# A change to a kernel

A Trainium2 kernel in Tile. Each change is traced through the code before it is run; then its result is given, and at the end why.

## The inputs

From the reference program:

~~~python
D_MODEL = 1024
BATCH = 1
SEQ = 1024
DEPTH = 2
N_META = 16
D_MIX = 1024
FOURIER_HEADS = 4
FOURIER_HEAD_DIM = 64
D_FOURIER = FOURIER_HEADS * FOURIER_HEAD_DIM
POOL_WINDOWS = (2, 4, 8, 16)
N_POOL_GROUPS = 4
POOL_GROUP_DIM = 64
D_POOL = N_POOL_GROUPS * POOL_GROUP_DIM
MLA_HEADS = 4
QK_NOPE_DIM = 128
QK_ROPE_DIM = 64
V_HEAD_DIM = 128
D_ATTN = MLA_HEADS * V_HEAD_DIM
Q_LORA_RANK = 384
KV_LORA_RANK = 256
ROPE_THETA = 10000.0
QUERY_BLOCK = 128
NORM_EPS = 1e-6
IN_SIZES = (D_FOURIER, D_FOURIER, D_POOL, D_POOL, Q_LORA_RANK, KV_LORA_RANK, QK_ROPE_DIM, D_ATTN)
D_IN = 2 * D_FOURIER + 2 * D_POOL + Q_LORA_RANK + KV_LORA_RANK + QK_ROPE_DIM + D_ATTN
kernel_name = "hymba_fnet_pool_mla_encoder"
_drawn_inputs = setup_inputs
def setup_inputs(seed: int = 0) -> dict:
    key = jax.random.key(seed)
    ks = jax.random.split(key, 13)
    f32 = jnp.float32
    nrm = lambda k, shape, fan: jax.random.normal(k, shape, f32) * (fan ** -0.5)
    return {
        "x": jax.random.normal(ks[0], (BATCH, SEQ, D_MODEL), f32),
        "meta_tokens": jax.random.normal(ks[1], (N_META, D_MODEL), f32),
        "norm_w": 1.0 + 0.02 * jax.random.normal(ks[2], (DEPTH, D_MODEL), f32),
        "w_in": nrm(ks[3], (DEPTH, D_MODEL, D_IN), D_MODEL),
        "fourier_w": nrm(ks[4], (DEPTH, FOURIER_HEADS, FOURIER_HEAD_DIM, FOURIER_HEAD_DIM), FOURIER_HEAD_DIM),
        "pool_w": nrm(ks[5], (DEPTH, N_POOL_GROUPS, POOL_GROUP_DIM, POOL_GROUP_DIM), POOL_GROUP_DIM),
        "pool_scale": 1.0 + 0.02 * jax.random.normal(ks[6], (DEPTH, D_POOL), f32),
        "q_norm_w": 1.0 + 0.02 * jax.random.normal(ks[7], (DEPTH, Q_LORA_RANK), f32),
        "w_uq": nrm(ks[8], (DEPTH, Q_LORA_RANK, MLA_HEADS * (QK_NOPE_DIM + QK_ROPE_DIM)), Q_LORA_RANK),
        "kv_norm_w": 1.0 + 0.02 * jax.random.normal(ks[9], (DEPTH, KV_LORA_RANK), f32),
        "w_ukv": nrm(ks[10], (DEPTH, KV_LORA_RANK, MLA_HEADS * (QK_NOPE_DIM + V_HEAD_DIM)), KV_LORA_RANK),
        "w_out": nrm(ks[11], (DEPTH, D_MIX, D_MODEL), D_MIX),
        "final_norm_w": 1.0 + 0.02 * jax.random.normal(ks[12], (D_MODEL,), f32),
    }
def setup_inputs(seed=0):
    import zlib
    import numpy as np
    out = dict(_drawn_inputs(seed))
    spreads = {}
    factors = {'norm_w': 4.224,
     'pool_scale': 7.785,
     'q_norm_w': 8.0,
     'kv_norm_w': 8.0,
     'final_norm_w': 2.888}
    for name, (base, spread) in spreads.items():
        noise = np.random.default_rng([zlib.crc32(name.encode()), seed]).standard_normal(out[name].shape)
        drawn = base * np.exp(spread * noise) if base else spread * noise
        out[name] = __import__('jax').numpy.asarray(drawn.astype(out[name].dtype))
    for name, factor in factors.items():
        out[name] = (out[name] * factor).astype(out[name].dtype)
    return out
~~~

## The kernel

This version passes the check below. Parts that the changes do not touch are left out, as marked.

~~~python
import math
from contextlib import ExitStack
import concourse.bass as bass
import concourse.tile as tile
from concourse import mybir
from concourse.masks import make_identity
from concourse._compat import with_exitstack
F32 = mybir.dt.float32
F32R = mybir.dt.float32r
AF = mybir.ActivationFunctionType
ALU = mybir.AluOpType
AX = mybir.AxisListType
P = 128
L = 1040
META = 16
DEPTH = 2
D = 1024
KC = D // P
HEADS = 4
EPS = 1e-6
SCALE = 192.0 ** -0.5
NF = 262
COL = dict(f=0, fg=256, p=512, pg=768, cq=1024, ckv=1408, kr=1664, ag=1728)
FULL = [(0, 348), (348, 348), (696, 344)]
REAL = [(0, 512), (512, 512)]
V_NORM, V_PS, V_Q, V_KV, V_FIN = 0, 16, 20, 26, 30
NVEC = 38
def fp(ap):
    return ap.bitcast(F32)
@with_exitstack
def hymba_encoder(ctx: ExitStack, tc: tile.TileContext, ht, win, wkr, vecs, fw, pw, wuq, wuk, wuv,
                  wout, cos_t, sin_t, dft_t, feat_t, fix_t, out):
    nc = tc.nc
    ctr = [0]
    def nm(s):
        ctr[0] += 1
        return f"{s}_{ctr[0]}"
    const = ctx.enter_context(tc.tile_pool(name="const", bufs=1))
    sl_pool = ctx.enter_context(tc.tile_pool(name="slabs", bufs=NSLAB))
    w_pool = ctx.enter_context(tc.tile_pool(name="weights", bufs=7))
    k2_pool = ctx.enter_context(tc.tile_pool(name="mid", bufs=NMID))
    sm_pool = ctx.enter_context(tc.tile_pool(name="small", bufs=4))
    psum = ctx.enter_context(tc.tile_pool(name="psum", bufs=6, space=bass.MemoryType.PSUM))
    dram = ctx.enter_context(tc.tile_pool(name="scratch", bufs=1, space=bass.MemoryType.DRAM))
    def slab(name, dt=F32, shape=(P, 1056)):
        return sl_pool.tile(list(shape), dt, tag="slab", name=nm(name))
    def mid(name, shape, dt=F32R):
        return k2_pool.tile(list(shape), dt, tag="mid", name=nm(name))
    def small(name, shape, bufs=4):
        return sm_pool.tile(list(shape), F32, tag=name, name=nm(name), bufs=bufs)
    def bank(tag="mm"):
        return psum.tile([P, 512], F32, tag=tag, name=nm(tag), bufs=NMM if tag == "mm" else 8 - NMM)
    def mm(o, a, b, first, last):
        nc.tensor.matmul(o, a, b, start=first, stop=last)
    def mm3(o, wh, wl, xh, xl, first, last):
        mm(o, wh, xh, first, False)
        mm(o, wh, xl, False, False)
        mm(o, wl, xh, False, last)
    def hilo(hi, lo, src):
        nc.scalar.copy(hi, src)
        nc.vector.tensor_tensor(lo, src, fp(hi), ALU.subtract)
    wide = const.tile([P, 512], F32R, name="ones")
    nc.vector.memset(fp(wide), 1.0)
    ones = wide[:, 0:P]
    warm = bank("t")
    for _ in range(NWARM):
        mm(warm, ones, wide, True, True)
    del warm
    ident = const.tile([P, P], F32, name="ident")
    make_identity(nc, ident)
    vec = const.tile([P, NVEC], F32, name="vec")
    fix = const.tile([P, 2, 16], F32, name="fix")
    turn = const.tile([P, 2], F32, name="turn")
    iv = ident[:, 0:96].rearrange("p (a t c) -> p t a c", a=3, t=2)
    def col(base, i):
        return vec[:, base + i:base + i + 1]
    jobs = []
    for l in range(DEPTH):
        for name in ("ckv", "kr", "p", "pg", "f", "fg", "ag", "cq"):
            if name == "kr":
                for hf in range(2):
                    jobs.append(("kr", wkr[l, :, 4 * hf:4 * hf + 4, :], 4, 64))
                continue
            halves = [(t, hf) for t in range({"ag": 4, "cq": 3}.get(name, 2)) for hf in range(2)]
            if l == 0 and name == "ckv":
                halves = [(0, 0), (1, 0), (0, 1), (1, 1)]
            for t, hf in halves:
# ... lines 88 to 100 left out
    raw, split = {}, {}
    pos = [0, 0, 0]
    def w_load(upto):
        while pos[0] < min(upto, len(jobs)):
            kind, src, k, m = jobs[pos[0]]
            t = w_pool.tile([P, k, m], F32, tag="raw", name=nm("wraw"), bufs=3)
            nc.sync.dma_start(t, src)
            raw[pos[0]] = t
            pos[0] += 1
    def w_split(upto):
        while pos[1] < min(upto, len(jobs)):
            i = pos[1]
            kind, src, k, m = jobs[i]
            r = raw.pop(i)
            if kind == "kr":
                t = w_pool.tile([P, k, 2 * m], F32R, tag="whl", name=nm("whl"))
                hilo(t[:, :, 0:m], t[:, :, m:2 * m], r)
                split[i] = (t, None)
            elif kind == "pair":
                t = slab("wp", F32R, (P, 2, k, m))
                hilo(t[:, 0], t[:, 1], r)
                split[i] = (t[:, 0], t[:, 1])
            else:
                hi = w_pool.tile([P, k, m], F32R, tag="whl", name=nm("whi"))
                lo = w_pool.tile([P, k, m], F32R, tag="whl", name=nm("wlo"))
                hilo(hi, lo, r)
                split[i] = (hi, lo)
            pos[1] += 1
    def w_get():
        i = pos[2]
        ahead = i + 1
        while ahead < min(i + 3, len(jobs)) and jobs[ahead][0] != "pair":
            ahead += 1
        w_load(ahead)
        w_split(ahead)
        w_load(ahead + 2)
        pos[2] += 1
        return split.pop(i)
    def inv_rms(ssq, n, count, eps_row=None, alloc=None, mul=1.0, more=()):
        alloc = alloc or slab
        v, y, t = alloc("v"), alloc("y"), alloc("nt")
        if n > 512:
            sh, sl = alloc("sh", F32R), alloc("sl", F32R)
            hilo(sh[:, :n], sl[:, :n], ssq[:, :n])
        for c0, m in (FULL if n == L else REAL if n == L - META else [(0, n)]):
            b = bank("t")
            if n > 512:
                mm(b[:, :m], ones, sh[:, c0:c0 + m], True, False)
                mm(b[:, :m], ones, sl[:, c0:c0 + m], False, True)
            else:
                parts = [ssq] + list(more)
                for i, q in enumerate(parts):
                    mm(b[:, :m], fp(ones), q[:, c0:c0 + m], i == 0, i == len(parts) - 1)
            if eps_row is None:
                nc.vector.tensor_scalar(v[:, c0:c0 + m], b[:, :m], 1.0 / count, EPS, ALU.mult, ALU.add)
            else:
                nc.vector.scalar_tensor_tensor(v[:, c0:c0 + m], b[:, :m], 1.0 / count, eps_row[:, c0:c0 + m],
                                               ALU.mult, ALU.add)
        nc.scalar.activation(y[:, :n], v[:, :n], AF.Abs_reciprocal_sqrt)
        nc.scalar.activation(t[:, :n], y[:, :n], AF.Square)
        nc.vector.scalar_tensor_tensor(t[:, :n], t[:, :n], -0.5 * mul, v[:, :n], ALU.mult, ALU.mult)
        nc.vector.scalar_tensor_tensor(y[:, :n], t[:, :n], 1.5 * mul, y[:, :n], ALU.add, ALU.mult)
        return v, y
    def add_square(acc, x, n):
        q = slab("sq")
        nc.scalar.activation(q[:, :n], x[:, :n], AF.Square)
        if acc is None:
            return q
        nc.vector.tensor_tensor(acc[:, :n], acc[:, :n], q[:, :n], ALU.add)
        return acc
    def norm_in(l, k, hh, hl, h):
        w = col(V_NORM, 8 * l + k)
        nc.scalar.activation(hh, h, AF.Copy, scale=w)
        nc.vector.scalar_tensor_tensor(hl, h, w, fp(hh), ALU.mult, ALU.subtract)
    h1_d = dram.tile([KC, P, L], F32, name="h1_d")
    part_d = [dram.tile([KC, P, L], F32, name=f"part_d{l}") for l in range(DEPTH)]
    gate_d = [dram.tile([HEADS, P, L], F32, name=f"gate_d{l}") for l in range(DEPTH)]
# ... lines 178 to 180 left out
    for i in range(2):
        kind, src, k, m = jobs[i]
        first.append((src, w_pool.tile([P, k, m], F32, tag="raw", name=nm("wraw"), bufs=3),
                      w_pool.tile([P, k, m], F32R, tag="whl", name=nm("whi")),
                      w_pool.tile([P, k, m], F32R, tag="whl", name=nm("wlo"))))
    def first_load(i, ks):
        src, r, hi, lo = first[i]
        nc.sync.dma_start(r[:, ks], src[:, ks])
    def first_split(i, ks):
        src, r, hi, lo = first[i]
        hilo(hi[:, ks], lo[:, ks], r[:, ks])
    for k in range(KC):
        h = slab("h")
        if k == 0:
            first_load(0, slice(0, 1))
        for c0, n in (FULL if k == 0 else [(0, L)]):
            nc.sync.dma_start(h[:, c0:c0 + n], ht[k, :, c0:c0 + n])
            if k == 0 and c0 == 0:
                first_load(1, slice(0, 1))
        if k == 1:
            first_load(0, slice(1, 4))
            first_load(1, slice(1, 4))
            pos[0] = 2
        hs.append(h)
        if k == 3:
            w_load(3)
    for k in range(KC):
        hh, hl = slab("hh", F32R), slab("hl", F32R)
        if k == 0:
            first_split(0, slice(0, 1))
        for c0, n in (FULL if k == 0 else [(0, L)]):
            norm_in(0, k, hh[:, c0:c0 + n], hl[:, c0:c0 + n], hs[k][:, c0:c0 + n])
            if k == 0 and c0 == 0:
                first_split(1, slice(0, 1))
        HH.append((hh, hl))
        if k == 0:
            for src, r, hi, lo in first:
                nc.gpsimd.tensor_copy(hi[:, 1, 0:1], fp(hh[:, 1000:1001]))
            first_split(0, slice(1, 4))
            first_split(1, slice(1, 4))
            for i in range(2):
                split[i] = first[i][2:]
            pos[1] = 2
            del first
    for h in hs:
        ssq = add_square(ssq, h, L)
    hs = []
    nc.sync.dma_start(fix, fix_t)
    for l in range(DEPTH):
        off = 0 if l == 0 else META
        NQ = L - off
        CQ = FULL if l == 0 else REAL
        h_src = ht if l == 0 else h1_d
        def in_tile(chunks, o0, evac):
            bs = [bank() for _ in chunks]
            for hf in range(2):
                hi, lo = w_get()
                for (c0, n), b in zip(chunks, bs):
                    for kk in range(4):
# ... lines 240 to 245 left out
            for (c0, n), b in zip(chunks, bs):
                evac(b[:, :n], c0, n)
        def run(gen):
            for _ in gen:
                pass
        def raw_tile(chunks, o0):
            z = slab("z")
            return z, in_tile(chunks, o0, lambda b, c0, n: nc.scalar.copy(z[:, c0:c0 + n], b))
        def scaled_tile(chunks, o0, shift=0, fn=None):
            z = slab("u")
            def evac(b, c0, n):
                o = z[:, shift + c0:shift + c0 + n]
                nc.vector.tensor_tensor(o, b, R[:, o0 + c0:o0 + c0 + n], ALU.mult)
                if fn is not None:
                    nc.scalar.activation(o, o, fn)
            return z, in_tile(chunks, o0, evac)
        def tile_now(pair):
            run(pair[1])
            return pair[0]
        zk = []
        if l == 0:
            zk = [slab("z"), slab("z")]
            bs = [[bank() for _ in FULL] for _ in range(2)]
            for hf in range(2):
                ws = [w_get(), w_get()]
# ... lines 271 to 276 left out
            for z, bt in zip(zk, bs):
                for (c0, n), b in zip(FULL, bt):
                    nc.scalar.copy(z[:, c0:c0 + n], b[:, :n])
            del ws, bs
            vh, R = inv_rms(ssq, L, D)
        else:
            zk.append(tile_now(raw_tile(FULL, 0)))
            vh, R = inv_rms(ssq, L, D)
            zk.append(tile_now(raw_tile(FULL, 0)))
        er = slab("er")
        nc.vector.tensor_scalar(er[:, :L], vh[:, :L], EPS, None, ALU.mult)
        s = add_square(add_square(None, zk[0], L), zk[1], L)
        del vh, ssq
        kz = slab("kz")
        ktmp = slab("ktmp")
        bs = [bank() for _ in FULL]
        for hf in range(2):
            t, _ = w_get()
            for ci, (c0, n) in enumerate(FULL):
                for kk in range(4):
                    k = 4 * hf + kk
                    b = bs[ci]
                    if k == 0:
                        mm(b[:, :n], t[:, kk, :], HH[k][0][:, c0:c0 + n], True, False)
                    mm(b[0:64, :n], t[:, kk, 0:64], HH[k][1][:, c0:c0 + n], False, False)
                    if k > 0:
                        mm(b[:, :n], t[:, kk, :], HH[k][0][:, c0:c0 + n], False, k == KC - 1)
        for (c0, n), b in zip(FULL, bs):
# ... lines 305 to 315 left out
        def normed(z, s, n, count, wbase, er_ap, mul=1.0):
            _, rr = inv_rms(s, n, count, er_ap, mul=mul)
            for i, zz in enumerate(z):
                nc.vector.scalar_tensor_tensor(zz[:, :n], zz[:, :n], col(wbase, i), rr[:, :n], ALU.mult, ALU.mult)
        def parts_of(z, n):
            res = []
            for zz in z:
                hi, lo = slab("ch", F32R), slab("cl", F32R)
                hilo(hi[:, :n], lo[:, :n], zz[:, :n])
                res.append((hi, lo))
            return res
# ... lines 327 to 372 left out
        MIX = [None] * 4
        def split_mix(i, m):
            hi, lo = slab("mh", F32R), slab("ml", F32R)
            hilo(hi[:, :NQ], lo[:, :NQ], m[:, :NQ])
            MIX[i] = (hi, lo)
        def pool_mix(j):
            m = slab("pm")
            hi, lo = yp[j]
            for c0, n in CQ:
                b = bank()
                mm3(b[:, :n], pwh[:, j, :], pwl[:, j, :], hi[:, off + c0:off + c0 + n], lo[:, off + c0:off + c0 + n],
                    True, True)
                nc.vector.scalar_tensor_tensor(m[:, c0:c0 + n], b[:, :n], col(V_PS, 2 * l + j), PG[j][:, c0:c0 + n],
                                               ALU.mult, ALU.mult)
            split_mix(2 + j, m)
            yp[j] = PG[j] = None
        FH = []
# ... lines 390 to 403 left out
        PG.append(tile_now(scaled_tile(CQ, off, fn=AF.Silu)))
        yp.append(windows(0))
        PG.append(tile_now(scaled_tile(CQ, off, fn=AF.Silu)))
# ... lines 407 to 411 left out
        FG = [tile_now(scaled_tile(CQ, off, fn=AF.Silu))]
# ... lines 413 to 423 left out
        for part in range(2):
# ... lines 425 to 429 left out
        FG.append(tile_now(scaled_tile(CQ, off, fn=AF.Silu)))
        Y = [slab("y0"), slab("y1")]
# ... lines 432 to 524 left out
        for t in range(3):
# ... lines 526 to 528 left out
            if t == 0:
                CK = parts_of(zk, L)
                del zk
            if t == 1:
                KRH, KRL = slab("krh", F32R), slab("krl", F32R)
                hilo(KRH[:, :L], KRL[:, :L], ka[:, :L])
                del ka
        del HH, z
        def nope(src, kc, chunks, name):
            hi, lo = slab(name + "h", F32R), slab(name + "l", F32R)
            wh, wl = w_get()
            for c0, n in chunks:
                b = bank()
                for k in range(kc):
                    mm3(b[:, :n], wh[:, k, :], wl[:, k, :], src[k][0][:, c0:c0 + n], src[k][1][:, c0:c0 + n],
                        k == 0, k == kc - 1)
                hilo(hi[:, c0:c0 + n], lo[:, c0:c0 + n], b[:, :n])
            return hi, lo
        KN = [nope(CK, 2, FULL, "kn") for _ in range(HEADS)]
        for o in range(KC):
# ... lines 549 to 559 left out
            if o == 0:
                normed(zq, s, NQ, 384, V_Q + 3 * l, er[:, off:off + NQ], SCALE)
                del s, er
            if o == 3:
                CQN = parts_of(zq, NQ)
                del zq
        del MIX
        cs, sn = slab("cos"), slab("sin")
        nc.sync.dma_start(cs[:, :NQ], cos_t[:, off:off + NQ])
# ... lines 569 to 571 left out
        w1, w2 = w_get(), w_get()
        for c0, n in CQ:
            r = slice(c0, c0 + n)
            b1, b2 = bank(), bank()
            for b, (wh, wl) in ((b1, w1), (b2, w2)):
                for k in range(3):
                    mm3(b[:, :n], wh[:, k, :], wl[:, k, :], CQN[k][0][:, r], CQN[k][1][:, r], k == 0, k == 2)
            nc.vector.tensor_tensor(q1[:, r], b1[:, :n], cs[:, r], ALU.mult)
            nc.vector.tensor_tensor(tb[:, r], b1[:, :n], sn[:, r], ALU.mult)
            nc.vector.tensor_tensor(ta[:, r], b2[:, :n], sn[:, r], ALU.mult)
            nc.vector.tensor_tensor(q2[:, r], b2[:, :n], cs[:, r], ALU.mult)
        nc.vector.tensor_tensor(q1[:, :NQ], q1[:, :NQ], ta[:, :NQ], ALU.subtract)
        nc.vector.tensor_tensor(q2[:, :NQ], q2[:, :NQ], tb[:, :NQ], ALU.add)
        del ta, tb, cs, sn
        parts = []
        for q in (q1, q2):
            hi, lo = slab("qrh", F32R), slab("qrl", F32R)
            hilo(hi[:, :NQ], lo[:, :NQ], q[:, :NQ])
            parts += [hi, lo]
        del q1, q2, q, hi, lo
        QR = []
        for h in range(HEADS):
            t = slab("qr", F32R)
            for i, src in enumerate(parts):
                nc.sync.dma_start(fp(t[32 * i:32 * i + 32, :NQ]), fp(src[32 * h:32 * h + 32, :NQ]))
            QR.append(t)
        del parts, src, t
        crh = const.tile([P, 2, 96], F32R, name=nm("crh"), tag="crh")
        crl = const.tile([P, 2, 96], F32R, name=nm("crl"), tag="crl")
        for i, t in enumerate((crh, crl)):
            for k in range(2):
                for r in range(0, 96, 16):
                    nc.vector.tensor_copy(t[:, k, r:r + 16], fp(CK[k][i][:, 1024:1040]))
        wv = [w_get() for _ in range(2)]
        VV = []
        vr = [const.tile([96, 512], F32R, name=nm("vr"), tag=f"vr{t}") for t in range(2)]
# ... lines 608 to 610 left out
        for c in range(9):
            b = bank()
            m = 96 if c == 8 else P
            for k in range(2):
# ... lines 615 to 619 left out
            if c == 8:
                for t in range(2):
                    nc.scalar.activation(vr[t], b[0:96, :], AF.Copy, scale=turn[0:96, t:t + 1])
                    nc.vector.scalar_tensor_tensor(vr[t][64:96, :], b[64:96, :], turn[64:96, t:t + 1],
                                                   fp(vr[t][64:96, :]), ALU.mult, ALU.subtract)
            else:
                v = slab("v", F32R, (P, 2, 512))
                hilo(v[:, 0, :], v[:, 1, :], b)
                VV.append(v)
        del CK, wv
        QN = [nope(CQN, 3, CQ, "qn") for _ in range(2)]
        groups = [(h, g, [256 * g, 256 * g + P]) for h in range(HEADS) for g in range(4)]
        def scores(h, c):
            qs = slice(c, c + P)
            (qh, ql), (kh, kl) = QN[h], KN[h]
            mx = small("mx", [P, 4])
            bs = []
            for i, (c0, n) in enumerate(FULL):
                ks = slice(c0, c0 + n)
                o = bank()[:, :n]
                mm(o, qh[:, qs], kh[:, ks], True, False)
                mm(o, qh[:, qs], kl[:, ks], False, False)
                mm(o, ql[:, qs], kh[:, ks], False, False)
                mm(o, QR[h][:, qs], KRH[:, ks], False, False)
                mm(o, QR[h][:, qs], KRL[:, ks], False, True)
                nc.vector.tensor_reduce(mx[:, i:i + 1], o, AX.X, ALU.max)
                bs.append(o)
            nc.vector.tensor_reduce(mx[:, 3:4], mx[:, 0:3], AX.X, ALU.max, negate=True)
            return P, mx, bs
        def rest_parts():
            q3, qr3 = mid("q3", [P, 4, P]), mid("qr3", [P, 64])
            nc.gpsimd.memset(fp(q3), 0.0)
            for h in range(HEADS):
                r = slice(16 * h, 16 * h + 16)
                nc.gpsimd.tensor_copy(q3[:, h, 16 * h:16 * h + 16], fp(QN[h][0][:, 1024:1040]))
                nc.gpsimd.tensor_copy(q3[:, h, 64 + 16 * h:80 + 16 * h], fp(QN[h][1][:, 1024:1040]))
                nc.gpsimd.tensor_copy(qr3[:, r], fp(QR[h][:, 1024:1040]))
            return q3, qr3
        def scores_rest(parts):
            q3, qr3 = parts
            mx = small("mx", [P, 4])
            s3, bs = slab("s3"), []
            for i, (c0, n) in enumerate(FULL):
                ks = slice(c0, c0 + n)
                b = bank()
                o, s = b[0:64, :n], s3[0:64, ks]
                for h in range(HEADS):
                    if h == 0:
                        mm(b[:, :n], q3[:, h, :], KN[h][0][:, ks], True, False)
                    mm(o, q3[:, h, 0:64], KN[h][1][:, ks], False, False)
                mm(o, qr3, KRH[:, ks], False, False)
                mm(o, qr3, KRL[:, ks], False, False)
                for h in range(1, HEADS):
                    mm(b[:, :n], q3[:, h, :], KN[h][0][:, ks], False, h == HEADS - 1)
                nc.scalar.copy(s, b[64:128, :n])
                nc.vector.tensor_tensor(s, o, s, ALU.add)
                nc.vector.tensor_reduce(mx[0:64, i:i + 1], s, AX.X, ALU.max)
                bs.append(s)
            nc.vector.tensor_reduce(mx[0:64, 3:4], mx[0:64, 0:3], AX.X, ALU.max, negate=True)
            return 64, mx, bs, s3
        def transposes_rest(p):
            t3 = sm_pool.tile([P, 2, 8, 64], F32R, tag="t3", name=nm("t3"), bufs=1)
            r3 = sm_pool.tile([16, 2, 64], F32R, tag="r3", name=nm("r3"), bufs=1)
            b = bank("t")
            bv = b.rearrange("p (a c) -> p a c", a=8)
            for kc in range(8):
                nc.tensor.transpose(bv[:, kc, :], p[0:64, kc * P:(kc + 1) * P], ident[0:64, 0:64])
            hilo(t3[:, 0], t3[:, 1], bv)
            b = bank("t")
            nc.tensor.transpose(b[0:16, 0:64], p[0:64, 1024:1040], ident[0:64, 0:64])
            hilo(r3[:, 0, :], r3[:, 1, :], b[0:16, 0:64])
            return t3, r3
        def soft(sc, rem=None):
            m, mx, bs, *own = sc
            p = own[0] if own else slab("p")
            sums = small("sums", [P, 4])
            for i, (c0, n) in enumerate(FULL):
                nc.scalar.activation(p[0:m, c0:c0 + n], bs[i], AF.Exp, bias=mx[0:m, 3:4],
                                     accum_out=sums[0:m, i:i + 1])
            nc.vector.tensor_reduce(sums[0:m, 3:4], sums[0:m, 0:3], AX.X, ALU.add)
            nc.vector.reciprocal(sums[0:m, 3:4], sums[0:m, 3:4])
            if rem is None:
                nc.vector.tensor_scalar(p[0:m, :L], p[0:m, :L], sums[0:m, 3:4], None, ALU.mult)
            else:
                nc.scalar.activation(rem, p[:, 1024:1040], AF.Copy, scale=sums[:, 3:4])
                nc.vector.tensor_scalar(p[:, :1024], p[:, :1024], sums[:, 3:4], None, ALU.mult)
            return p
        def transposes(grp, which):
            h, g, rem, ps, pt = grp
            extra = l == 0 and g == 3
            hr = slice(16 * h, 16 * h + 16)
            for kp in which:
                b = bank("t")
                if kp == 4:
                    nc.tensor.transpose(b[0:32, 0:P], rem, ident)
                    pr = sm_pool.tile([96, P], F32R, tag="pr", name=nm("pr"), bufs=2)
                    nc.scalar.copy(pr[0:32, :], b[0:32, 0:P])
                    nc.scalar.copy(pr[64:96, :], fp(pr[0:32, :]))
                    nc.vector.tensor_tensor(pr[32:64, :], b[0:32, 0:P], fp(pr[0:32, :]), ALU.subtract)
                    pt[4] = [pr]
                    if extra:
                        pe_ = sm_pool.tile([96, 16], F32R, tag="pe", name=nm("pe"), bufs=1)
                        nc.gpsimd.memset(fp(pe_), 0.0)
                        for r, i in ((0, 0), (32, 1), (64, 0)):
                            nc.gpsimd.tensor_copy(pe_[r:r + 16, :], fp(rest[1][:, i, hr]))
                        pt[4].append(pe_)
                    continue
                hi, lo = mid("pth", [P, 2, 272]), mid("ptl", [P, 2, 272])
                bv = b.rearrange("p (a c) -> p a c", a=2)
                for a in range(2):
                    kc = 2 * kp + a
                    for t in range(2):
                        nc.tensor.transpose(bv[:, a, t * P:(t + 1) * P], ps[t][:, kc * P:(kc + 1) * P], ident)
                hilo(hi[:, :, 0:256], lo[:, :, 0:256], bv)
                if extra:
                    for i, t in enumerate((hi, lo)):
                        nc.gpsimd.tensor_copy(t[:, :, 256:272], fp(rest[0][:, i, 2 * kp:2 * kp + 2, hr]))
                pt[kp] = (hi, lo)
        gate, mixa, WP = {}, {}, []
        def values(grp):
            h, g, _, _, pt = grp
            c = 256 * g
            n = min(256 if l or g < 3 else 272, NQ - c)
            if h not in mixa:
                mixa[h] = (slab("mah", F32R), slab("mal", F32R))
            b = bank()
            vs = slice(h * P, h * P + P)
            for kc in range(8):
                ph, pl = pt[kc // 2][0][:, kc % 2, 0:n], pt[kc // 2][1][:, kc % 2, 0:n]
                mm(b[:, :n], VV[kc][:, 0, vs], ph, kc == 0, False)
                mm(b[:, :n], VV[kc][:, 0, vs], pl, False, False)
                mm(b[:, :n], VV[kc][:, 1, vs], ph, False, False)
            mm(b[:, 0:P], vr[0][:, vs], pt[4][0], False, False)
            if n > 256:
                mm(b[:, 256:n], vr[0][:, vs], pt[4][1], False, False)
            mm(b[:, P:256], vr[1][:, vs], pt[4][0], False, True)
            m = small("om", [P, 272], 2)
            nc.vector.tensor_tensor(m[:, :n], b[:, :n], gate[h][:, c:c + n], ALU.mult)
            hi, lo = mixa[h]
            hilo(hi[:, c:c + n], lo[:, c:c + n], m[:, :n])
        CO = [(0, 256), (256, 256), (512, 264), (776, 264)] if l == 0 else [(256 * i, 256) for i in range(4)]
        last = l + 1 == DEPTH
        HN, ssn, sq_end = [], None, []
        def out_mm(ci, o):
            c0, n = CO[ci]
            b = bank()
            for k in range(4):
                mm3(b[:, :n], WP[o][0][:, k, :], WP[o][1][:, k, :], mixa[k][0][:, c0:c0 + n],
                    mixa[k][1][:, c0:c0 + n], k == 0, k == 3)
            return b
        def out_load(ci, q):
            c0, n = CO[ci]
            t = slab("hq", shape=(P, 4, 264))
            nc.sync.dma_start(t[:, :, :n], part_d[l][4 * q:4 * q + 4, :, c0:c0 + n].rearrange("o p n -> p o n"))
            return t
        def out_evac(ci, o, b, t):
            c0, n = CO[ci]
            cs_ = slice(c0, c0 + n)
            h = t[:, o % 4, :n]
            nc.vector.tensor_tensor(h, h, b[:, :n], ALU.add)
            if not last:
                norm_in(l + 1, o, HN[o][0][:, cs_], HN[o][1][:, cs_], h)
            if o == 0:
                nc.scalar.activation(ssn[:, cs_], h, AF.Square)
            else:
                q = mid("sq", [P, 272], F32)
                nc.scalar.activation(q[:, :n], h, AF.Square)
                if last and ci == 3 and o >= 6:
                    sq_end.append(q)
                    return
                eng = nc.vector if last and ci == 3 else nc.gpsimd
                eng.tensor_tensor(ssn[:, cs_], ssn[:, cs_], q[:, :n], ALU.add)
            if last and ci < 3:
                nc.scalar.activation(h, h, AF.Copy, scale=col(V_FIN, o))
            if not last and o % 4 == 3:
                nc.sync.dma_start(h1_d[o - 3:o + 1, :, cs_].rearrange("o p n -> p o n"), t[:, :, :n])
        def final_rms(ci):
            c0, n = CO[ci]
            return inv_rms(ssn[:, c0:c0 + n], n, D, more=sq_end, alloc=lambda s_, dt=F32: mid(s_, [P, 272], dt))[1]
        def final_out(ci, ts, r):
            c0, n = CO[ci]
            for o in range(KC):
                h = ts[o // 4][:, o % 4, :n]
                eng = nc.gpsimd if ci == 2 or o in (1, 3, 5) else nc.vector
                eng.tensor_tensor(h, h, r[:, :n], ALU.mult)
                if o % 2 == 1:
                    nc.sync.dma_start(out[o - 1:o + 1, :, c0:c0 + n].rearrange("o p n -> p o n"),
                                      ts[o // 4][:, o % 4 - 1:o % 4 + 1, :n])
        prev, pend, rest = None, None, None
        for gi, (h, g, tiles) in enumerate(groups):
            if g == 0:
                gate[h] = slab("gate")
                nc.sync.dma_start(gate[h][:, :NQ], gate_d[l][h, :, :NQ])
            cur = (h, g, small("rm", [P, 32], 3), [], [None] * 5)
            sc = scores(h, tiles[0])
            if gi == 0:
                cur[3].append(soft(sc, cur[2][:, 0:16]))
                QN.append(nope(CQN, 3, CQ, "qn"))
            if pend is not None:
                values(pend)
                if pend[1] == 3:
                    gate.pop(pend[0])
            if gi > 0:
                cur[3].append(soft(sc, cur[2][:, 0:16]))
            if prev is not None:
                transposes(prev, (0, 1))
            sc = scores(h, tiles[1])
            if gi == 0:
                QN.append(nope(CQN, 3, CQ, "qn"))
                del CQN
                if l == 0:
                    rest = rest_parts()
            if prev is not None:
                transposes(prev, (2, 3, 4))
                prev[3].clear()
            cur[3].append(soft(sc, cur[2][:, 16:32]))
            if l == 0 and gi == 2:
                rest = soft(scores_rest(rest))
            if l == 0 and gi == 3:
                rest = transposes_rest(rest)
            if g == 3:
                QN[h] = KN[h] = QR[h] = None
            if gi >= 12:
                WP += [w_get(), w_get()]
            pend, prev = prev, cur
        del QN, KN, QR, KRH, KRL
        values(pend)
        tq = out_load(0, 0)
        early = [out_mm(0, o) for o in range(3)]
        transposes(prev, (0, 1, 2, 3, 4))
        prev[3].clear()
        early.append(out_mm(0, 3))
        values(prev)
        del VV, prev, cur, pend, rest
        gate.clear()
        if not last:
            HN += [(slab("hh", F32R), slab("hl", F32R)) for _ in range(KC)]
        ssn = slab("ssq")
        fin, r = None, None
        for ci in range(4):
            ts = []
            for o in range(KC):
                if o % 4 == 0:
                    t = tq if tq is not None else out_load(ci, o // 4)
                    tq = None
                    ts.append(t)
                b = early.pop(0) if early else out_mm(ci, o)
                out_evac(ci, o, b, t)
                if o == 1 and fin is not None:
                    r = final_rms(ci - 1)
            if last:
                if fin is not None:
                    final_out(ci - 1, fin, r)
                fin = ts
            del t, ts
        if last:
            for o in range(KC):
                h = fin[o // 4][:, o % 4, :CO[3][1]]
                nc.scalar.activation(h, h, AF.Copy, scale=col(V_FIN, o))
            final_out(3, fin, final_rms(3))
        else:
            HH, ssq = HN, ssn
        del mixa, WP, HN, ssn, fin, r
NSLAB = 36
NMID = 10
NMM = 6
NWARM = 9
TILE_OF = dict(f=0, fg=2, p=4, pg=6, cq=8, ckv=11, ag=13)
def _tables():
    import numpy as np
    def parts(x):
        hi = x.astype(np.float32)
        def r12(v):
            m, e = np.frexp(v)
            return np.ldexp(np.rint(m * 4096.0) / 4096.0, e)
        hi = r12(x)
        lo = r12(x - hi)
        return hi.astype(np.float32), lo.astype(np.float32)
    inv = np.float32(1.0) / (10000.0 ** (np.arange(0, 64, 2) / 64)).astype(np.float32)
    ang = (np.arange(L, dtype=np.float32)[:, None] * inv[None, :]).astype(np.float64)
    cos_t = np.tile(np.cos(ang).astype(np.float32).T, (4, 1))
    sin_t = np.tile(np.sin(ang).astype(np.float32).T, (4, 1))
    n = np.arange(261)
    dft = np.zeros((4, 261, 2, NF), np.float32)
    half = np.where((n == 0) | (n == 260), 0.5, 1.0)[:, None]
    for ty in range(4):
        odd = ty % 2
        k = 2 * np.arange(260 if odd else 261) + odd
        th = 2.0 * np.pi * ((n[:, None] * k[None, :]) % L) / L
        t = (np.cos(th) if ty < 2 else np.sin(th)) * half
        t[np.abs(t) < 1e-12] = 0.0
        dft[ty, :, 0, :len(k)], dft[ty, :, 1, :len(k)] = parts(t)
    main = np.zeros((4, 3, P, 2, NF), np.float32)
    main[:, 0:2] = dft[:, 0:256].reshape(4, 2, P, 2, NF)
    for ty in range(4):
        e = 5 * (ty % 2)
        for r, i in ((0, 0), (32, 0), (64, 1)):
            main[ty, 2, r + e:r + e + 5, 0] = dft[ty, 256:261, i]
    dft = main
    c = np.arange(64)
    th = 2.0 * np.pi * ((c[:, None] * c[None, :]) % 64) / 64
    feat = np.zeros((P, 2, P), np.float32)
    nrm = 1.0 / math.sqrt(L * 64)
    for b in range(2):
        feat[64 * b:64 * b + 64, 0, 64 * b:64 * b + 64] = np.cos(th) * nrm
        feat[64 * b:64 * b + 64, 1, 64 * b:64 * b + 64] = np.sin(th) * nrm
    fix = np.ones((P, 2, 16), np.float32)
    for g, w in enumerate((2, 4, 8, 16)):
        r = slice(64 * (g % 2), 64 * (g % 2) + 64)
        for s in range(16):
            i = s if s < 8 else L - 16 + s
            cnt = min(i + w // 2, L) - max(i - w // 2, 0)
            fix[r, g // 2, s] = w / cnt
    return dict(cos_t=cos_t, sin_t=sin_t, dft_t=dft, feat_t=feat, fix_t=fix)
def layout(x, meta_tokens, norm_w, w_in, fourier_w, pool_w, pool_scale, q_norm_w, w_uq, kv_norm_w, w_ukv,
# ... lines 935 to 941 left out
    for name, c0 in starts.items():
        for t in range(cnt.get(name, 2)):
            win[:, TILE_OF[name] + t] = w4[..., c0 + P * t:c0 + P * t + P].transpose(0, 2, 1, 3)
    wkr = w4[..., 1664:1728].transpose(0, 2, 1, 3)
    def cols(v):
        return v.reshape(-1, P).T
    vecs = np.concatenate([cols(norm_w), cols(pool_scale), cols(q_norm_w), cols(kv_norm_w), cols(final_norm_w)], 1)
    fw = np.zeros((DEPTH, 2, P, P), np.float32)
    pw = np.zeros((DEPTH, 2, P, P), np.float32)
    for j in range(2):
        for b in range(2):
            s = slice(64 * b, 64 * b + 64)
            fw[:, j, s, s] = fourier_w[:, 2 * j + b]
            pw[:, j, s, s] = pool_w[:, 2 * j + b]
# ... lines 956 to 966 left out
_INS = ["ht", "win", "wkr", "vecs", "fw", "pw", "wuq", "wuk", "wuv", "wout", "cos_t", "sin_t", "dft_t", "feat_t",
        "fix_t"]
def kernel(**inputs):
# ... lines 970 to 975 left out
    for name in _INS:
        a = np.ascontiguousarray(lay[name])
        arrays[f"in_{name}"] = a
        args.append(nc.dram_tensor(f"in_{name}", a.shape, mybir.dt.from_np(a.dtype), kind="ExternalInput").ap())
    args.append(nc.dram_tensor("out_0", (KC, P, L - META), F32, kind="ExternalOutput").ap())
# ... lines 981 to 986 left out
~~~

## The check

Each version is built for the chip and then run in the instruction-level simulator with its race detector on. The run must end, and the outputs must be finite and agree with the reference within bounds. A version can fail by a data race, a semaphore race, a deadlock, NaN or inf, wrong values, a read of memory that it has not written, or a refusal by the build. The simulator fills memory that was never written with NaN and refuses most reads of bytes that still belong to an earlier tile. Tile gives a tile its slot at its first write; tiles of one tag take their slots in the order in which the code first writes them, while other ready work may be reordered; a deadlock over slots is found when the kernel is built. The race detector takes semaphore waits and drains, with what follows from them, as order. Queue order serves between TensorE's matmuls and transposes, except in the row-tile case below; on another engine it does not order a compute instruction's write after an earlier compute instruction's read, whatever the distance. It also counts as data races, when nothing orders them, two engines on one PSUM bank and 32-partition quadrant, reads included; two matmuls from different row tiles of one tiling mode into one bank and quadrant; and two Pool instructions in which different Q7 cores both read or both write the same 16 partitions, the cores being counted from each operand's start partition. A wait on an engine's compute instruction covers its earlier compute instructions. Most reads of SBUF or PSUM bytes last written under another tensor's name are refused, padding included.

## Change 1, to the kernel above

~~~diff
--- before.py
+++ after.py
@@ -38,18 +38,28 @@
     const = ctx.enter_context(tc.tile_pool(name="const", bufs=1))
     sl_pool = ctx.enter_context(tc.tile_pool(name="slabs", bufs=NSLAB))
     w_pool = ctx.enter_context(tc.tile_pool(name="weights", bufs=7))
-    k2_pool = ctx.enter_context(tc.tile_pool(name="mid", bufs=NMID))
     sm_pool = ctx.enter_context(tc.tile_pool(name="small", bufs=4))
-    psum = ctx.enter_context(tc.tile_pool(name="psum", bufs=6, space=bass.MemoryType.PSUM))
     dram = ctx.enter_context(tc.tile_pool(name="scratch", bufs=1, space=bass.MemoryType.DRAM))
     def slab(name, dt=F32, shape=(P, 1056)):
         return sl_pool.tile(list(shape), dt, tag="slab", name=nm(name))
+    phase = []
+    def open_phase(name, bufs):
+        cms = [tc.tile_pool(name=nm(name), bufs=bufs, reuse_waits="tile"),
+               tc.tile_pool(name=nm(name + "_psum"), bufs=2, space=bass.MemoryType.PSUM, reuse_waits="tile")]
+        phase[:] = [name, cms] + [c.__enter__() for c in cms]
+    def close_phase():
+        for c in reversed(phase[1]):
+            c.__exit__(None, None, None)
     def mid(name, shape, dt=F32R):
-        return k2_pool.tile(list(shape), dt, tag="mid", name=nm(name))
+        return phase[2].tile(list(shape), dt, tag="mid", name=nm(name))
+    def pbuf(name, shape, dt=F32R):
+        return phase[2].tile(list(shape), dt, tag="part", name=nm(name), bufs=NPART)
     def small(name, shape, bufs=4):
         return sm_pool.tile(list(shape), F32, tag=name, name=nm(name), bufs=bufs)
     def bank(tag="mm"):
-        return psum.tile([P, 512], F32, tag=tag, name=nm(tag), bufs=NMM if tag == "mm" else 8 - NMM)
+        front = phase[0] == "front"
+        tag = tag if front else "mm"
+        return phase[3].tile([P, 512], F32, tag=tag, name=nm(tag), bufs=(6 if front else 4) if tag == "mm" else 2)
     def mm(o, a, b, first, last):
         nc.tensor.matmul(o, a, b, start=first, stop=last)
     def mm3(o, wh, wl, xh, xl, first, last):
@@ -59,6 +69,7 @@
     def hilo(hi, lo, src):
         nc.scalar.copy(hi, src)
         nc.vector.tensor_tensor(lo, src, fp(hi), ALU.subtract)
+    open_phase("front", NMID)
     wide = const.tile([P, 512], F32R, name="ones")
     nc.vector.memset(fp(wide), 1.0)
     ones = wide[:, 0:P]
@@ -227,6 +238,8 @@
     hs = []
     nc.sync.dma_start(fix, fix_t)
     for l in range(DEPTH):
+        if l > 0:
+            open_phase("front", NMID)
         off = 0 if l == 0 else META
         NQ = L - off
         CQ = FULL if l == 0 else REAL
@@ -628,6 +641,9 @@
                 VV.append(v)
         del CK, wv
         QN = [nope(CQN, 3, CQ, "qn") for _ in range(2)]
+        b = b1 = b2 = o = None
+        close_phase()
+        open_phase("back", NSQ)
         groups = [(h, g, [256 * g, 256 * g + P]) for h in range(HEADS) for g in range(4)]
         def scores(h, c):
             qs = slice(c, c + P)
@@ -647,7 +663,8 @@
             nc.vector.tensor_reduce(mx[:, 3:4], mx[:, 0:3], AX.X, ALU.max, negate=True)
             return P, mx, bs
         def rest_parts():
-            q3, qr3 = mid("q3", [P, 4, P]), mid("qr3", [P, 64])
+            q3 = phase[2].tile([P, 5, P], F32R, tag="q3", name=nm("q3"), bufs=1)
+            qr3, q3 = q3[:, 4, 0:64], q3[:, 0:4, :]
             nc.gpsimd.memset(fp(q3), 0.0)
             for h in range(HEADS):
                 r = slice(16 * h, 16 * h + 16)
@@ -704,37 +721,47 @@
                 nc.scalar.activation(rem, p[:, 1024:1040], AF.Copy, scale=sums[:, 3:4])
                 nc.vector.tensor_scalar(p[:, :1024], p[:, :1024], sums[:, 3:4], None, ALU.mult)
             return p
-        def transposes(grp, which):
+        def transposes(grp):
             h, g, rem, ps, pt = grp
-            extra = l == 0 and g == 3
-            hr = slice(16 * h, 16 * h + 16)
-            for kp in which:
-                b = bank("t")
-                if kp == 4:
-                    nc.tensor.transpose(b[0:32, 0:P], rem, ident)
-                    pr = sm_pool.tile([96, P], F32R, tag="pr", name=nm("pr"), bufs=2)
-                    nc.scalar.copy(pr[0:32, :], b[0:32, 0:P])
-                    nc.scalar.copy(pr[64:96, :], fp(pr[0:32, :]))
-                    nc.vector.tensor_tensor(pr[32:64, :], b[0:32, 0:P], fp(pr[0:32, :]), ALU.subtract)
-                    pt[4] = [pr]
-                    if extra:
-                        pe_ = sm_pool.tile([96, 16], F32R, tag="pe", name=nm("pe"), bufs=1)
-                        nc.gpsimd.memset(fp(pe_), 0.0)
-                        for r, i in ((0, 0), (32, 1), (64, 0)):
-                            nc.gpsimd.tensor_copy(pe_[r:r + 16, :], fp(rest[1][:, i, hr]))
-                        pt[4].append(pe_)
-                    continue
-                hi, lo = mid("pth", [P, 2, 272]), mid("ptl", [P, 2, 272])
-                bv = b.rearrange("p (a c) -> p a c", a=2)
-                for a in range(2):
-                    kc = 2 * kp + a
+            for kq in range(2):
+                b = phase[3].tile([P, 2, 512], F32, tag="tt", name=nm("tt"), bufs=2)
+                for a in range(4):
+                    ks = slice((4 * kq + a) * P, (4 * kq + a + 1) * P)
                     for t in range(2):
-                        nc.tensor.transpose(bv[:, a, t * P:(t + 1) * P], ps[t][:, kc * P:(kc + 1) * P], ident)
-                hilo(hi[:, :, 0:256], lo[:, :, 0:256], bv)
-                if extra:
-                    for i, t in enumerate((hi, lo)):
-                        nc.gpsimd.tensor_copy(t[:, :, 256:272], fp(rest[0][:, i, 2 * kp:2 * kp + 2, hr]))
-                pt[kp] = (hi, lo)
+                        for r in range(2):
+                            rows = slice(64 * r, 64 * r + 64)
+                            o = b[:, r, 64 * (2 * a + t):64 * (2 * a + t) + 64]
+                            nc.tensor.transpose(o, ps[t][rows, ks], ident[rows, rows])
+                pt[kq] = b
+        def evict(grp, kq):
+            h, g, rem, ps, pt = grp
+            b = pt[kq]
+            hi, lo = pbuf("pth", [P, 4, 272]), pbuf("ptl", [P, 4, 272])
+            hv = hi[:, :, 0:256].rearrange("p a (t c) -> p a t c", t=2)
+            lv = lo[:, :, 0:256].rearrange("p a (t c) -> p a t c", t=2)
+            for r in range(2):
+                cols = slice(64 * r, 64 * r + 64)
+                hilo(hv[:, :, :, cols], lv[:, :, :, cols], b[:, r, :].rearrange("p (a t c) -> p a t c", a=4, t=2))
+            if l == 0 and g == 3:
+                for i, t in enumerate((hi, lo)):
+                    nc.gpsimd.tensor_copy(t[:, :, 256:272], fp(rest[0][:, i, 4 * kq:4 * kq + 4, 16 * h:16 * h + 16]))
+            pt[kq] = (hi, lo)
+        def last_keys(grp):
+            h, g, rem, ps, pt = grp
+            b = bank()
+            nc.tensor.transpose(b[0:32, 0:P], rem, ident)
+            pr = sm_pool.tile([96, P], F32R, tag="pr", name=nm("pr"), bufs=2)
+            nc.scalar.copy(pr[0:32, :], b[0:32, 0:P])
+            nc.scalar.copy(pr[64:96, :], fp(pr[0:32, :]))
+            nc.vector.tensor_tensor(pr[32:64, :], b[0:32, 0:P], fp(pr[0:32, :]), ALU.subtract)
+            pt[2] = [pr]
+            if l == 0 and g == 3:
+                pe_ = sm_pool.tile([96, 16], F32R, tag="pe", name=nm("pe"), bufs=1)
+                nc.gpsimd.memset(fp(pe_), 0.0)
+                for r, i in ((0, 0), (32, 1), (64, 0)):
+                    nc.gpsimd.tensor_copy(pe_[r:r + 16, :], fp(rest[1][:, i, 16 * h:16 * h + 16]))
+                pt[2].append(pe_)
+            ps.clear()
         gate, mixa, WP = {}, {}, []
         def values(grp):
             h, g, _, _, pt = grp
@@ -745,14 +772,18 @@
             b = bank()
             vs = slice(h * P, h * P + P)
             for kc in range(8):
-                ph, pl = pt[kc // 2][0][:, kc % 2, 0:n], pt[kc // 2][1][:, kc % 2, 0:n]
+                if kc == 4:
+                    yield
+                ph, pl = (q[:, kc % 4, 0:n] for q in pt[kc // 4])
                 mm(b[:, :n], VV[kc][:, 0, vs], ph, kc == 0, False)
                 mm(b[:, :n], VV[kc][:, 0, vs], pl, False, False)
                 mm(b[:, :n], VV[kc][:, 1, vs], ph, False, False)
-            mm(b[:, 0:P], vr[0][:, vs], pt[4][0], False, False)
+                if kc % 4 == 3:
+                    ph = pl = pt[kc // 4] = None
+            mm(b[:, 0:P], vr[0][:, vs], pt[2][0], False, False)
             if n > 256:
-                mm(b[:, 256:n], vr[0][:, vs], pt[4][1], False, False)
-            mm(b[:, P:256], vr[1][:, vs], pt[4][0], False, True)
+                mm(b[:, 256:n], vr[0][:, vs], pt[2][1], False, False)
+            mm(b[:, P:256], vr[1][:, vs], pt[2][0], False, True)
             m = small("om", [P, 272], 2)
             nc.vector.tensor_tensor(m[:, :n], b[:, :n], gate[h][:, c:c + n], ALU.mult)
             hi, lo = mixa[h]
@@ -795,7 +826,7 @@
                 nc.sync.dma_start(h1_d[o - 3:o + 1, :, cs_].rearrange("o p n -> p o n"), t[:, :, :n])
         def final_rms(ci):
             c0, n = CO[ci]
-            return inv_rms(ssn[:, c0:c0 + n], n, D, more=sq_end, alloc=lambda s_, dt=F32: mid(s_, [P, 272], dt))[1]
+            return inv_rms(ssn[:, c0:c0 + n], n, D, more=sq_end, alloc=lambda s_, dt=F32: pbuf(s_, [P, 272], dt))[1]
         def final_out(ci, ts, r):
             c0, n = CO[ci]
             for o in range(KC):
@@ -805,34 +836,38 @@
                 if o % 2 == 1:
                     nc.sync.dma_start(out[o - 1:o + 1, :, c0:c0 + n].rearrange("o p n -> p o n"),
                                       ts[o // 4][:, o % 4 - 1:o % 4 + 1, :n])
-        prev, pend, rest = None, None, None
+        def turn_over(grp):
+            transposes(grp)
+            evict(grp, 0)
+            last_keys(grp)
+        prev, pend, rest, gen = None, None, None, iter(())
         for gi, (h, g, tiles) in enumerate(groups):
             if g == 0:
                 gate[h] = slab("gate")
                 nc.sync.dma_start(gate[h][:, :NQ], gate_d[l][h, :, :NQ])
-            cur = (h, g, small("rm", [P, 32], 3), [], [None] * 5)
+            cur = (h, g, small("rm", [P, 32], 3), [], [None] * 3)
             sc = scores(h, tiles[0])
+            if pend is not None:
+                evict(pend, 1)
+                gen = values(pend)
+                next(gen)
+            cur[3].append(soft(sc, cur[2][:, 0:16]))
             if gi == 0:
-                cur[3].append(soft(sc, cur[2][:, 0:16]))
                 QN.append(nope(CQN, 3, CQ, "qn"))
-            if pend is not None:
-                values(pend)
-                if pend[1] == 3:
-                    gate.pop(pend[0])
-            if gi > 0:
-                cur[3].append(soft(sc, cur[2][:, 0:16]))
-            if prev is not None:
-                transposes(prev, (0, 1))
+            if gi == 1:
+                turn_over(prev)
             sc = scores(h, tiles[1])
             if gi == 0:
                 QN.append(nope(CQN, 3, CQ, "qn"))
                 del CQN
                 if l == 0:
                     rest = rest_parts()
-            if prev is not None:
-                transposes(prev, (2, 3, 4))
-                prev[3].clear()
+            run(gen)
+            if pend is not None and pend[1] == 3:
+                gate.pop(pend[0])
             cur[3].append(soft(sc, cur[2][:, 16:32]))
+            if gi > 1:
+                turn_over(prev)
             if l == 0 and gi == 2:
                 rest = soft(scores_rest(rest))
             if l == 0 and gi == 3:
@@ -843,13 +878,16 @@
                 WP += [w_get(), w_get()]
             pend, prev = prev, cur
         del QN, KN, QR, KRH, KRL
-        values(pend)
         tq = out_load(0, 0)
-        early = [out_mm(0, o) for o in range(3)]
-        transposes(prev, (0, 1, 2, 3, 4))
-        prev[3].clear()
-        early.append(out_mm(0, 3))
-        values(prev)
+        early = [out_mm(0, 0)]
+        evict(pend, 1)
+        run(values(pend))
+        early.append(out_mm(0, 1))
+        turn_over(prev)
+        early.append(out_mm(0, 2))
+        evict(prev, 1)
+        run(values(prev))
+        del gen
         del VV, prev, cur, pend, rest
         gate.clear()
         if not last:
@@ -880,9 +918,13 @@
         else:
             HH, ssq = HN, ssn
         del mixa, WP, HN, ssn, fin, r
+        b = h = None
+        sq_end.clear()
+        close_phase()
 NSLAB = 36
 NMID = 10
-NMM = 6
+NSQ = 3
+NPART = 4
 NWARM = 9
 TILE_OF = dict(f=0, fg=2, p=4, pg=6, cq=8, ckv=11, ag=13)
 def _tables():
~~~

### Trace

1. The diff, hunk by hunk.
 - Pools: `k2_pool` and `psum` go. `open_phase` makes an SBUF pool and a PSUM pool per phase. `bank` gives 6 "mm" + 2 "t" banks in "front"; in "back" every request becomes tag "mm" with 4 slots. `pbuf` adds tag "part", 4 slots.
 - `open_phase("front")` before `wide`, and again at `l > 0`; `close_phase`/`open_phase("back", NSQ)` after the first two `QN`.
 - `rest_parts`: `q3` and `qr3` become views of one [P,5,P] tile.
 - `transposes` is split into `transposes` (tag "tt", [P,2,512], 2 slots), `evict` and `last_keys`; the transposes take 64 rows each.
 - `values` becomes a generator that yields at `kc == 4`; `pt` shrinks to 3 entries.
 - `final_rms` allocates from `pbuf`.
 - The group loop and its tail are reordered; `NMM` goes, `NSQ = 3` and `NPART = 4` come.

2. PSUM total. Front: 6 + 2 = 8 banks. Back: "mm" 4 × 2 KiB plus "tt" 2 × 4 KiB is 8 + 8 = 16 KiB per partition, the whole PSUM that the Trainium skill gives (PSUM page). It fits exactly.

3. Row tiles. Do the 64-row transposes put two row tiles in one bank? `o = b[:, r, 64 * (2 * a + t):...]` has `r` selecting a 512-word half, so rows 0-63 write the first bank and rows 64-127 the second. Each "tt" slot keeps that split. The PSUM page's collision between row tiles is avoided by index `r`.

4. Transposed layout. Column 64·(2a+t) for a = 0..3, t = 0..1 ends at 512. `evict` reads "p (a t c)" with a=4, t=2 and writes `hv[:, :, :, cols]`, query 128t + 64r + c. For a=3, t=1, r=1 the source starts at word 448 of bank 1 and the target at query 192. `ident[rows, rows]` is an identity block on the same partitions as its input. These values are right.

5. Generator order. Group 0 gets `turn_over` at gi=1 and `evict(pend, 1)` at gi=2. `next(gen)` stops after kc=3, `run(gen)` finishes kc=4..7 and then uses `pt[2]`, set by `last_keys` in the previous trip. At the end `pend` is group 14 and `prev` group 15; both receive `evict(…, 1)` and a full run. The operands are written before they are read.

6. "part" and "tt" slots. `evict(k,0)` and `evict(k,1)` take two slots each. The first half of `values(k)` frees the first pair before `evict(k+1,0)` is written. For "tt", `evict(k,0)` and `evict(k,1)` free both slots before `transposes(k+1)`. Neither tag has a cycle.

7. "mm" slots in a middle trip, gi=5. `scores` takes three, `values` the fourth. `soft` frees the three without needing `values`, then the second `scores` takes three. With `values` open that is 4 of 4, and `run(gen)` closes it. In the tail, `early` holds three and `values(prev)` one: 4 again. These close.

8. "mm" slots at gi=0, where `nope` also asks for banks. The order of first writes is: `scores(h, tiles[0])` 3 banks, `soft` (p0), `nope` for QN[2], `scores(h, tiles[1])` 3 banks, `nope` for QN[3], and only then `cur[3].append(soft(sc, cur[2][:, 16:32]))` (p1). The three banks of the second `scores` are read by that last `soft`, whose Exp writes slab p1. So during QN[3] one bank is left of 4. Can `nope` run on a single bank? That depends on its evacuation, `hilo(hi[:, c0:c0 + n], lo[:, c0:c0 + n], b[:, :n])`, getting slabs.

9. Slabs at that moment, tag "slab", 36 slots, l=0:
 - `KN`: 4 heads × 2 = 8.
 - `VV`: 8 (c = 0..7), total 16.
 - `QR`: 4, total 20. `KRH`, `KRL`: total 22.
 - `CQN`: 384/128 = 3 chunks × hi, lo = 6, total 28.
 - `QN[0]`, `QN[1]`: 4, total 32.
 - `gate[0]`: 33. p0: 34. `QN[2]`: 36.

 All 36 are taken, and QN[3] wants two more. `CQN` is still to be read by QN[3]. p0 is read by `transposes` of group 0, which reads both `ps[0]` and `ps[1]` and whose "part" and "mm" work comes later. Every other slab has later readers too.

10. That total, 38, exceeds `NSLAB` in the passing kernel as well, so it has to be resolved there. In the old kernel six "mm" banks exist. With three held by the second `scores`, three remain, and `for c0, n in chunks` over FULL has exactly three chunks. All of QN[3]'s matmuls can therefore finish into three separate banks before any evacuation. Those are the last readers of `CQN`, so its six slabs come free, QN[3]'s `hi` and `lo` get slots, and p1 follows. The old kernel lives on 3 + 3 = 6 banks.

11. The same point with four banks. Chunk 0 (columns 0-347) of QN[3] takes the fourth bank. Its evacuation needs slab `hi`, and none is free. Chunk 1 needs a bank: the fourth waits for chunk 0's evacuation, the other three for `soft` of tile 1. That `soft` first writes p1, a slab whose first write stands after QN[3]'s `hi` and `lo` in the code, and tiles of a tag are first written in that order. `CQN` cannot come free, because chunks 1 and 2 have not read it. The cycle is: QN[3] `hi` → release of `CQN` → chunk 1 matmul → a bank → chunk 0 evacuation (needs `hi`) or Exp of tile 1 (needs p1, behind `hi`).

12. Can anything else break the cycle? Reordering ready work does not help, since none of these instructions is ready. The turn-over of group 0 could release p0, but `transposes` also reads `ps[1]`, which is p1. `rest_parts` uses tag "q3" and touches no slab. Even if the gate slab were not yet taken, `hi` would take slot 36 and `lo` would still wait, and `hilo` needs both to drain the bank. In l=1, `REAL` has two chunks and would need two free banks, with one present, so the same point would stop there too.

13. Lifetime by Python name does not rescue or add to this. In the old code `b1` and `b2` stay bound through attention while six banks are needed, so a slot is freed by its accessors, not by the name. `sc` staying bound at the second `close_phase` depends on builder behaviour not printed, and no finding rests on it.

14. Remaining place: `qr3 = q3[:, 4, 0:64]` is written for columns 16h..16h+15, h = 0..3, thus all 64, before `scores_rest` reads it. The memset covers the four q3 planes.

15. Weighing. Values, layouts and bank separation hold. The fault met first is a cycle over slots at l=0, gi=0: cutting "mm" from 6 to 4 leaves one bank for QN[3] while the slab tag is full. It is independent of schedule and should be found while the kernel is built. Forecast: deadlock. The residual doubt is a slab release hidden in the left-out lines.

Verdict before the run: it deadlocks (chance of passing: 7 in 100).

### Result

The version deadlocked.

~~~text
DeadlockException: Deadlock detected!
Tile pe_753_4644 (needed by I-4645, InstMemset from kernel.py::760) is waiting for a slot of tag 'pe' of pool 'small' (bufs=1); all of that tag's slots are held by pe_657_4038.
Tile wraw_853_5263 (needed by I-5264, InstDMACopy from kernel.py::118) is waiting for a slot of tag 'raw' of pool 'weights' (bufs=3); all of that tag's slots are held by wraw_517_3161, wraw_525_3205, wraw_851_5258.
Tile mm_551_3361 (needed by I-3362, InstMatmult from kernel.py::64) is waiting for a slot of tag 'mm' of pool 'back_psum_530' (bufs=4); all of that tag's slots are held by mm_545_3325, mm_546_3332, mm_547_3339, mm_550_3349.
Tile qnh_548_3347 (needed by I-3359, InstTensorCopy from kernel.py::70) is waiting for a slot of tag 'slab' of pool 'slabs' (bufs=36); all of that tag's slots are held by ch_426_2684, ch_428_2688, ch_430_2692, cl_427_2685, cl_429_2689, cl_431_2693, gate_531_3251, knh_358_2314, knh_366_2349, knh_374_2384, knh_382_2419, knl_359_2315, knl_367_2350, knl_375_2385, knl_383_2420, krh_345_2216, krl_346_2217, p_537_3277, qnh_513_3155, qnh_521_3199, qnh_539_3286, qnl_514_3156, qnl_522_3200, qnl_540_3287, qr_482_3002, qr_483_3007, qr_484_3012, qr_485_3017, v_497_3071, v_499_3081, v_501_3091, v_503_3101,  [cut]
If the tiles on a line above must be live at the same time, raise bufs= for their tag or give some of them another tag.
  line 1023, in kernel: with tile.TileContext(nc, schedule_with_timeline_sim=True) as tc:
~~~

## Trying a fix

Steps 8 to 11 found it: `mm_545` to `mm_547` are the second `scores`, `mm_550` QN[3]'s first chunk, `mm_551` its second, `qnh_548` its `hi`. QN[3] needs three banks free together; building it before those scores gives them without more PSUM.

~~~diff
--- before.py
+++ after.py
@@ -855,10 +855,10 @@
             if gi == 0:
                 QN.append(nope(CQN, 3, CQ, "qn"))
+                QN.append(nope(CQN, 3, CQ, "qn"))
+                del CQN
             if gi == 1:
                 turn_over(prev)
             sc = scores(h, tiles[1])
             if gi == 0:
-                QN.append(nope(CQN, 3, CQ, "qn"))
-                del CQN
                 if l == 0:
                     rest = rest_parts()
~~~

QN[2] fills slab 36 and drains its banks. QN[3] then finishes all three chunks in separate banks, the six CQN slabs come free, and its `hi` and `lo` follow. The second tile's p slab is the 33rd. At gi=2 and gi=3 the slabs fill again, but `transposes(prev)` needs only "tt" slots and frees two. The tail peaks at four banks. Doubts left: SBUF space in the back phase and a fault that the deadlock hid. Chance of passing: 77 in 100.

The patched version passed the check.

The run confirms that the slot cycle is gone and that no second fault hid behind it; the patched version was not run on a chip. The patch cures the fault and keeps all four "mm" slots and the rest of the change. It gives up QN[3]'s place between the second `scores` and its `soft`. The pass settles the doubts over space and the tail.

## Why change 1 failed

The deciding rule is Tile's slot order: tiles of one tag are first written in code order. The second tile's p slab therefore cannot pass QN[3]'s pair, and its Exp cannot free the scores' banks. Before the change, six banks let all reads of `CQN` finish while those scores were held. The 'pe' and 'raw' waits are likely downstream.

On a chip. The build stops while the instructions are being ordered, so no program exists and nothing reaches a chip.

The trace in hindsight. Steps 8 to 11 decided it; the forecast and its cause were right. Step 12's words that `rest_parts` "touches no slab" are too strong: it takes no slab slot, but it reads the `QN` and `QR` slabs; the conclusion stands. Step 12's claim that l=1 would stop at the same point is not run. Step 13 left `sc` at the second `close_phase` open; the patched version leaves `sc` bound as well and passes, so that doubt is settled.

To carry over. When a change lowers the slot count of a PSUM tag, recount at each point where one group of banks waits for a later reader while another loop needs several banks before it can free the full SBUF tag that its own evacuation writes.
